# A change to a kernel

A Trainium2 kernel in Tile for eight cores. Each change is traced through the code before it is run; then its result is given, and at the end why.

## The inputs

From the reference program:

~~~python
D_MODEL = 1024
BATCH = 1
SEQ = 512
DEPTH = 1
ATTN_HEADS = 8
ATTN_HEAD_DIM = 64
ATTN_V_DIM = 2 * ATTN_HEAD_DIM
Q_BLOCK = 128
NUM_BUCKETS = 32
MAX_DISTANCE = 128
SSM_EXPAND = 2
SSM_D_INNER = SSM_EXPAND * D_MODEL
SSM_HEAD_DIM = 64
SSM_HEADS = SSM_D_INNER // SSM_HEAD_DIM
SSM_GROUPS = 4
SSM_HEADS_PER_GROUP = SSM_HEADS // SSM_GROUPS
SSM_STATE = 128
SSM_CONV = 4
SSM_CHUNK = 128
D_FF = 2816
FFN_CONV = 3
RMS_EPS = 1e-6
SUBLN_EPS = 1e-5
Q_COLS = ATTN_HEADS * 2 * ATTN_HEAD_DIM
K_COLS = ATTN_HEADS * 2 * ATTN_HEAD_DIM
V_COLS = ATTN_HEADS * ATTN_V_DIM
Z_COLS = SSM_D_INNER
BC_COLS = SSM_GROUPS * SSM_STATE
XBC_COLS = SSM_D_INNER + 2 * BC_COLS
DT_COLS = SSM_HEADS
GATE_COLS = 2 * D_MODEL
IN_COLS = Q_COLS + K_COLS + V_COLS + Z_COLS + XBC_COLS + DT_COLS + GATE_COLS
kernel_name = "hybrid_diffattn_mamba2_gated_convffn"
~~~

The reference program's inputs, by name, type and shape, before any split over the cores:

~~~text
x: bfloat16 [1, 512, 1024]
rel_bias: bfloat16 [32, 8]
norm_mix_g: bfloat16 [1, 1024]
w_in: bfloat16 [1, 1024, 10272]
q_norm_g: bfloat16 [1, 64]
k_norm_g: bfloat16 [1, 64]
lambda_q1: bfloat16 [1, 64]
lambda_k1: bfloat16 [1, 64]
lambda_q2: bfloat16 [1, 64]
lambda_k2: bfloat16 [1, 64]
attn_subln_g: bfloat16 [1, 128]
conv_ssm_w: bfloat16 [1, 4, 3072]
conv_ssm_b: bfloat16 [1, 3072]
dt_bias: bfloat16 [1, 32]
a_log: bfloat16 [1, 32]
d_skip: bfloat16 [1, 32]
ssm_norm_g: bfloat16 [1, 2048]
w_proj_attn: bfloat16 [1, 1024, 1024]
w_proj_ssm: bfloat16 [1, 2048, 1024]
w_out: bfloat16 [1, 1024, 1024]
norm_ffn_g: bfloat16 [1, 1024]
w_up: bfloat16 [1, 1024, 5632]
conv_ffn_w: bfloat16 [1, 3, 5632]
conv_ffn_b: bfloat16 [1, 5632]
w_down: bfloat16 [1, 2816, 1024]
~~~

## The kernel

This version passes the check below. Parts that the changes do not touch are left out, as marked.

~~~python
import ml_dtypes
import numpy as np
import concourse.bass as bass
from concourse import mybir
BF = mybir.dt.bfloat16
FH = mybir.dt.float16
F32 = mybir.dt.float32
A = mybir.ActivationFunctionType
OP = mybir.AluOpType
AX = mybir.AxisListType
ET = mybir.EngineType
GR = [list(range(8))]
def input_shard_spec():
    return {}
def _bucket(n):
    n = np.maximum(n, 0)
    nf = np.maximum(n, 1).astype(np.float32)
    large = 16 + (np.log(nf / np.float32(16)) / np.float32(np.log(128 / 16)) * np.float32(16)).astype(np.int32)
    return np.where(n < 16, n, np.minimum(large, 31))
def _consts():
    p = np.arange(128)
    eye = np.eye(128)
# ... lines 23 to 42 left out
def kernel(tc, ins, outs):
# ... lines 44 to 50 left out
    V, S, G, T, D = nc.vector, nc.scalar, nc.gpsimd, nc.tensor, nc.sync
    with tc.sbuf_pool(name="sb", bufs=1) as sb, tc.psum_pool(name="ps", bufs=6) as pp, \
            tc.tile_pool(name="dr", bufs=1, space=bass.MemoryType.DRAM) as dp, \
            tc.manual_schedule(engines={ET.PE, ET.Activation, ET.DVE, ET.SP}):
        TAGS = {}
        for tag, n, names in (
            ("t8a", 1, "hT oall"), ("dg4", 1, "dcw dfw"), ("wpa", 1, "wpa wdm0"), ("wpsA", 1, "wpsA wdm1"), ("wpsB", 1, "wpsB wdm2"),
            ("wxs", 1, "wxs everyA"), ("wz", 1, "wz everyB"),
            ("f2", 3, "qr kr orr acc am cf cfB cfC"), ("pad", 4, "padxs0 padxs1 padB padC up0 up1 up2 up3 up4 up5"),
            ("s1", 5, "qsq ksq osq ysq0 ysq1 dec0 dec1 dec2 dec3 yos0 yos1 sg0 sg1 sg2 cc0 cc1"),
            ("at", 4, "at0 at1 at2 at3 gT0 gT1 gT2"), ("u0", 1, "xw"), ("u1", 1, "wvd x1"), ("u2", 1, "mix qn"), ("u3", 1, "mxT kn"), ("u4", 1, "h2 cvB"),
# ... lines 62 to 66 left out
        def st(shape, dt, name):
            if name in TAGS:
                return sb.tile(shape, dt, name=name, tag=TAGS[name][0], bufs=TAGS[name][1])
            return sb.tile(shape, dt, name=name)
        def ps(dt=F32, n=512):
            return pp.tile([128, n], dt, name="bank", tag="bank")
        def psl(n=512):
            return pp.tile([128, n], F32, name="bankL", tag="bankL", bufs=2)
        def mm(o, l, r, start, stop):
            T.matmul(o, l, r, start=start, stop=stop, skip_group_check=True)
        wtile = st([128, 512], BF, "wtile")
        V.memset(wtile[:], 0.0)
        def warm(n):
            p_ = ps()
            for _ in range(n):
                mm(p_[:], wtile[:, 0:128], wtile[:], True, True)
        xt = st([128, 4, 1024], BF, "xt")
        ident = st([128, 128], FH, "ident")
        cbf = st([128, 3, 128], BF, "cbf")
        pk0 = st([8, 128], BF, "pk0")
        D.dma_start(out=xt[:, 0, :], in_=ins["x"][0, 0:128, :])
        S.dma_start(out=xt[:, 1, :], in_=ins["x"][0, 128:256, :])
        D.dma_start(out=xt[:, 2, :], in_=ins["x"][0, 256:384, :])
        S.dma_start(out=xt[:, 3, :], in_=ins["x"][0, 384:512, :])
        S.preload_act_table_set("natural_log_exp_and_others")
        D.dma_start(out=ident[:], in_=idd[:, :])
        D.dma_start(out=cbf[:], in_=cbfd[:, :].rearrange("p (a b) -> p a b", a=3))
        D.dma_start(out=pk0[:], in_=ins["norm_mix_g"][0].rearrange("(k p) -> k p", p=128))
        identb, trib, lowb = [cbf[:, i, :] for i in range(3)]
        oht = st([33, 384], FH, "oht")
        D.dma_start(out=oht[:], in_=ohd[:, :])
        relc = st([33, 1], BF, "relc")
        V.memset(relc[32:33, :], 1.0)
        D.dma_start(out=relc[0:32, :], in_=ins["rel_bias"][:, bass.ds(pid, 1)])
# ... lines 101 to 124 left out
        G.dma_start(out=dsk[:], in_=ins["d_skip"][0, bass.ds(pidg * 4, 4)].partition_broadcast(128))
        pf = st([4, 2, 352], BF, "pf")
        G.dma_start(out=pf[0:3, :, :], in_=ins["conv_ffn_w"][0].rearrange("t (h c) -> t h c", h=2)[:, :, bass.ds(pidg * 352, 352)])
        G.dma_start(out=pf[3:4, :, :], in_=ins["conv_ffn_b"].rearrange("t (h c) -> t h c", h=2)[:, :, bass.ds(pidg * 352, 352)])
        eps6 = st([128, 1], F32, "eps6")
        eps5 = st([128, 1], F32, "eps5")
# ... lines 131 to 149 left out
        def x_stats():
            for t2 in range(2):
                tt = slice(2 * t2, 2 * t2 + 2)
                for t in (2 * t2, 2 * t2 + 1):
                    S.activation(junk[:], xt[:, t, 0:512], A.Square, accum_out=ssx[:, 0, t:t + 1])
                    V.scalar_tensor_tensor(junk2[:], xt[:, t, 512:1024], 1.0, xt[:, t, 512:1024], OP.mult, OP.mult,
                                           accum_out=ssx[:, 1, t:t + 1])
                V.tensor_tensor(ssx[:, 0, tt], ssx[:, 0, tt], ssx[:, 1, tt], OP.add)
                S.activation(rstd[:, tt], ssx[:, 0, tt], A.Ln, scale=1.0 / 1024, bias=eps6[:])
                S.activation(rstd[:, tt], rstd[:, tt], A.Exp, scale=-0.5)
            for t in range(4):
                V.tensor_scalar(diag[:, t, :], ident[:], rstd[:, t:t + 1], None, OP.mult)
        win = ins["w_in"][0]
        def wload(name, c0, n, tile=None, sl=None, np_=2):
            t_ = tile if tile is not None else st([128, 8, n], BF, name)
            dst = t_[:] if sl is None else t_[:, :, sl[0]:sl[1]]
            kn_ = 8 // np_
            for kh in range(np_):
                D.dma_start(out=dst[:, kh * kn_:kh * kn_ + kn_, :], in_=win[kh * kn_ * 128:(kh + 1) * kn_ * 128, c0].rearrange("(k p) c -> p k c", p=128))
            return t_
# ... lines 170 to 173 left out
        wload("wdt", bass.ds(pid * 4 + 8192, 4), 4, wvd, (128, 132), np_=1)
        warm(8)
        g0p = psl(n=8)
        mm(g0p[:, 0:8], pk0[:], identb[0:8, 0:8], True, True)
        g0 = st([128, 8], F32, "g0")
        fp = psl(n=384)
        mm(fp[:, 0:384], relc[:].to_broadcast([33, 128]), oht[:], True, True)
        fv = st([128, 384], FH, "fv")
        x_stats()
        V.tensor_copy(g0[:], g0p[:])
        V.tensor_copy(fv[:], fp[:, 0:384])
        fdr = dp.tile([128, 384], FH, name="fdr")
        D.dma_start(out=fdr[:, :], in_=fv[:])
# ... lines 187 to 190 left out
        D.dma_start(out=tb[:], in_=fdr[:, :].flatten()[127:127 + 128 * 383].rearrange("(q w) -> q w", w=383)[:, 0:256])
        wz = wload("wz", bass.ds(pid * 256 + 3072, 256), 256)
        wg = st([128, 8, 2, 128], BF, "wg")
        for q in range(2):
            D.dma_start(out=wg[:, :, q, :], in_=win[:, bass.ds(pid * 128 + 8224 + q * 1024, 128)].rearrange("(k p) c -> p k c", p=128))
        sel16 = st([128, 2, 2, 128], FH, "sel16")
        D.dma_start(out=sel16[:], in_=s16d[:, :].rearrange("p (a b c) -> p a b c", a=2, b=2))
        sel32 = st([128, 2, 128], F32, "sel32")
        D.dma_start(out=sel32[:], in_=s32d[:, :].rearrange("p (a b) -> p a b", a=2))
        wpa = st([128, 8, 1024], BF, "wpa")
        wpad = ins["w_proj_attn"][0].rearrange("(k p) c -> p k c", p=128)
        for i in range(4):
            D.dma_start(out=wpa[:, 2 * i:2 * i + 2, :], in_=wpad[:, 2 * i:2 * i + 2, :])
        wps = [st([128, 8, 1024], BF, "wps" + c) for c in "AB"]
        wpsd = ins["w_proj_ssm"][0].rearrange("(k p) c -> p k c", p=128)
        for i in range(8):
            D.dma_start(out=wps[i // 4][:, 2 * (i % 4):2 * (i % 4) + 2, :], in_=wpsd[:, 2 * i:2 * i + 2, :])
        xr = st([128, 2, 256], BF, "xr")
        gfB = st([128, 256], BF, "gfB")
        for q4 in range(4):
            D.dma_start(out=xr[q4 * 32:q4 * 32 + 32],
                        in_=ins["x"][0, bass.ds(pid * 64, 64), q4 * 256:(q4 + 1) * 256].rearrange("(h t) c -> t h c", h=2))
            D.dma_start(out=gfB[q4 * 32:q4 * 32 + 32, :],
                        in_=ins["norm_ffn_g"][0, q4 * 256:(q4 + 1) * 256].partition_broadcast(32))
        wod = ins["w_out"][0].rearrange("(j r q c) n -> r j c q n", j=2, r=4, q=4)
        wo = st([128, 2, 4, 1024], BF, "wo")
        MW = (128, 128, 96)
        wu = st([128, 8, 704], BF, "wu")
        scr = dp.tile([4, 2], BF, name="scr")
        wdv = ins["w_down"][0].rearrange("(r c) n -> c r n", c=352)
        wdm = []
        def load_wo(r):
            for j in range(2):
                D.dma_start(out=wo[r * 32:r * 32 + 32, j, :, :], in_=wod[r, j])
        for r in range(3):
            load_wo(r)
        def load_wu(hf, kh):
            D.dma_start(out=wu[:, 4 * kh:4 * kh + 4, hf * 352:(hf + 1) * 352],
                        in_=ins["w_up"][0][512 * kh:512 * kh + 512, bass.ds(pid * 352 + hf * 2816, 352)].rearrange("(k p) c -> p k c", p=128))
        def load_wd(m, rs=(0, 2, 4, 6)):
            if len(wdm) == m:
                wdm.append(st([128, 8, 1024], BF, "wdm%d" % m))
            for r in rs:
                D.dma_start(out=wdm[m][0:MW[m], r:r + 2, :], in_=wdv[m * 128:m * 128 + MW[m], r:r + 2, :])
        hT = st([128, 8, 512], FH, "hT")
        hp = [ps() for k in range(6)]
        for t in range(4):
            for k in range(6):
                mm(hp[k][:, t * 128:(t + 1) * 128], xt[:, t, k * 128:(k + 1) * 128], diag[:, t, :], True, True)
        for k in range(8):
            if k < 6:
                p_ = hp[k]
            else:
                p_ = ps()
                for t in range(4):
                    mm(p_[:, t * 128:(t + 1) * 128], xt[:, t, k * 128:(k + 1) * 128], diag[:, t, :], True, True)
            if k % 2 == 0:
                S.activation(hT[:, k, :], p_[:], A.Copy, scale=g0[:, k:k + 1])
            else:
                V.tensor_scalar(hT[:, k, :], p_[:], g0[:, k:k + 1], None, OP.mult)
        def proj_into(p_, w, c0):
            for k in range(8):
                mm(p_[:], w[:, k, c0:c0 + 128], hT[:, k, :], k == 0, k == 7)
            return p_
        def projT(w, c0):
            return proj_into(ps(), w, c0)
        qp = projT(wq, 0)
        qsq = st([128, 512], BF, "qsq")
        S.activation(qsq[:], qp[:], A.Square)
        pcp = psl(n=32)
        for m in range(4):
            mm(pcp[:, m * 8:m * 8 + 8], pk[:, m, :], identb[0:8, 0:8], True, True)
        pc = st([128, 4, 8], F32, "pc")
        V.tensor_copy(pc[:].rearrange("p a b -> p (a b)"), pcp[:, 0:32])
        gq8 = st([128, 1], F32, "gq8")
        V.tensor_scalar(gq8[:], pc[:, 0, 6:7], 0.125, None, OP.mult)
        gsub = st([128, 1], F32, "gsub")
        V.tensor_scalar(gsub[:], pc[:, 2, 5:6], 0.8, None, OP.mult)
        kp = projT(wk, 0)
        ksq = st([128, 512], BF, "ksq")
        S.activation(ksq[:], kp[:], A.Square)
        def qk_norm(nm, p_, sq, gcol):
            s_ = ps()
            mm(s_[:], blkb[:], sq[:], True, True)
            r_ = st([128, 512], F32, nm + "r")
            S.activation(r_[:], s_[:], A.Ln, bias=eps6[:])
            S.activation(r_[:], r_[:], A.Exp, scale=-0.5)
            o_ = st([128, 512], FH, nm + "n")
            V.scalar_tensor_tensor(o_[:], p_[:], gcol, r_[:], OP.mult, OP.mult)
            return o_
        vrow = st([128, 4, 128], FH, "vrow")
        dtr = st([128, 4, 4], F32, "dtr")
        def v_part(t2):
            p_ = ps(n=264)
            for tt in range(2):
                t = t2 * 2 + tt
                for k in range(8):
                    mm(p_[:, tt * 132:tt * 132 + 132], hT[:, k, t * 128:(t + 1) * 128], wvd[:, k, :], k == 0, k == 7)
            pv = p_[:].rearrange("p (t c) -> p t c", t=2)
            V.tensor_tensor(dtr[:, 2 * t2:2 * t2 + 2, :], pv[:, :, 128:132], dtb[:].unsqueeze(1).to_broadcast([128, 2, 4]), OP.add)
            return pv
        vp0 = v_part(0)
# ... lines 293 to 302 left out
        S.activation(dta[:], dta[:], A.Exp)
        S.activation(dta[:], dta[:], A.Ln, bias=1.0)
        dt = st([128, 16], F32, "dt")
        V.scalar_tensor_tensor(dt[:], dtrf, 0.0, dta[:], OP.max, OP.add)
        adt = st([128, 4, 4], F32, "adt")
        V.scalar_tensor_tensor(adt[:], dt[:].rearrange("p (c h) -> p c h", c=4), -1.0,
# ... lines 309 to 311 left out
        for h in range(4):
            for c in range(4):
                G.tensor_scalar(wall[:, h, c, :], trib, adtf[:, c * 4 + h:c * 4 + h + 1], None, OP.mult)
        xpad, xc, cf = {}, {}, {}
        def pad_evac(nm, p_, on_act):
            xp = st([128, 516], BF, "pad" + nm)
            G.memset(xp[:, 0:4], 0.0)
            if on_act:
                S.activation(xp[:, 4:516], p_[:], A.Copy)
            else:
                V.tensor_copy(xp[:, 4:516], p_[:])
            xpad[nm] = xp
        def conv_head(m, nm, p_):
            pad_evac(nm, p_, True)
            f_ = st([128, 512], F32, "cf" + nm)
            S.activation(f_[:], p_[:], A.Identity, scale=pc[:, m, 3:4], bias=pc[:, m, 4:5])
            cf[nm] = f_
        def conv_taps(m, nm):
            f_ = cf[nm]
            for tap in range(3):
                V.scalar_tensor_tensor(f_[:], xpad[nm][:, 1 + tap:513 + tap], pc[:, m, tap:tap + 1], f_[:], OP.mult, OP.add)
        dcw = st([128, 8, 128], BF, "dcw")
        def conv_diag(m):
            for i in range(4 * m, 4 * m + 4):
                V.tensor_scalar(dcw[:, i, :], identb, pc[:, i // 4, i % 4:i % 4 + 1], None, OP.mult)
        dgd = st([128, 2, 128], BF, "dgd")
        dcol = st([128, 2], F32, "dcol")
        for hh in range(2):
            G.tensor_copy(dcol[hh * 64:hh * 64 + 64, :], dsk[hh * 64:hh * 64 + 64, hh:4:2])
        for j in range(2):
            G.tensor_scalar(dgd[:, j, :], identb, dcol[:, j:j + 1], None, OP.mult)
        Pm, rr, sms, mxs = {}, {}, {}, {}
        def scores_mm(i):
            w_ = (i + 1) * 128
            b0 = max(w_ - 256, 0)
            sp = []
            for m in range(2):
                s_ = ps()
                mm(s_[:, 0:w_], qn[64 * m:64 * m + 64, i * 128:(i + 1) * 128], kn[64 * m:64 * m + 64, 0:w_], True, False)
                mm(s_[:, b0:w_], ident[:], tb[:, 256 - (w_ - b0):256], False, True)
                sp.append(s_)
            return sp
        def softmax(i, sp):
            w_ = (i + 1) * 128
            sms[i] = st([128, 2], F32, "sm%d" % i)
            mxs[i] = st([128, 2], F32, "mx%d" % i)
            Pm[i] = []
            for m in range(2):
                V.tensor_reduce(mxs[i][:, m:m + 1], sp[m][:, 0:w_], AX.X, OP.max, negate=True)
                p_ = st([128, w_], FH, "P%d%d" % (i, m))
                S.activation(p_[:], sp[m][:, 0:w_], A.Exp, bias=mxs[i][:, m:m + 1], accum_out=sms[i][:, m:m + 1])
                Pm[i].append(p_)
        def softdiag(i):
            r_ = st([128, 2], F32, "rs%d" % i)
            V.reciprocal(r_[:], sms[i][:])
            V.tensor_tensor(r_[:, 1:2], r_[:, 1:2], nlam[:], OP.mult)
            dg = st([128, 2, 128], FH, "dg%d" % i)
            for m in range(2):
                V.tensor_scalar(dg[:, m, :], ident[:], r_[:, m:m + 1], None, OP.mult)
            rr[i] = dg
        dec, E_ = [], []
        def seg_dec(h):
            s_ = ps()
            mm(s_[:], lowb, wall[:, h].rearrange("p c t -> p (c t)"), True, True)
            d_ = st([128, 512], BF, "dec%d" % h)
            S.activation(d_[:], s_[:], A.Exp)
            dec.append(d_)
        zs, zg, ats, atp = {}, {}, {}, {}
        def conv_mm(m, nm):
            c_ = ps()
            for tap in range(4):
                mm(c_[:], dcw[:, 4 * m + tap, :], xpad[nm][:, 1 + tap:513 + tap], tap == 0, tap == 3)
            return c_
        def conv_act(m, nm, c_):
            o_ = st([128, 512], BF, "cv" + nm)
            if c_ is None:
                S.activation(o_[:], cf[nm][:], A.Silu)
            else:
                S.activation(o_[:], c_[:], A.Silu, bias=pc[:, m, 4:5])
            xc[nm] = o_
        def att_a(i):
            atp[i] = ps()
            for j in range(i + 1):
                sl = slice(j * 128, (j + 1) * 128)
                mm(atp[i][:, sl], Pm[i][0][:, sl], rr[i][:, 0, :], True, False)
                mm(atp[i][:, sl], Pm[i][1][:, sl], rr[i][:, 1, :], False, True)
        def att_evac(i, on_act=False):
            at = st([128, 512], FH, "at%d" % i)
            (S.copy if on_act else V.tensor_copy)(at[:, 0:(i + 1) * 128], atp[i][:, 0:(i + 1) * 128])
            ats[i] = at
        def att_o(i):
            for j in range(i + 1):
                mm(oT[:, i * 128:(i + 1) * 128], vrow[:, j, :], ats[i][:, j * 128:(j + 1) * 128], j == 0, j == i)
        def z_act(j):
            zs[j] = st([128, 512], BF, "zs%d" % j)
            S.activation(zs[j][:], zp[j][:], A.Silu)
        def z_gain(j):
            zg[j] = st([128, 512], BF, "zg%d" % j)
            S.activation(zg[j][:], zs[j][:], A.Copy, scale=pc[:, j, 5:6])
# ... lines 411 to 442 left out
        V.tensor_tensor(ex[:, 0:12], ltb[:, 16:28], ltb[:, 0:12], OP.subtract)
        V.tensor_tensor(ex[:, 12:20], ex[:, 0:8], ltb[:, 20:28], OP.add)
        V.tensor_tensor(ex[:, 20:24], ex[:, 12:16], ltb[:, 24:28], OP.add)
        S.activation(ex[:], ex[:], A.Exp)
        xs1p = projT(wxs, 128)
# ... lines 448 to 456 left out
        att_a(2)
        att_evac(2, True)
        pad_evac("xs1", xs1p, False)
        seg_dec(1)
        conv_diag(0)
        zp = [proj_into(psl(), wz, 0)]
        conv_diag(1)
        oT = psl()
        seg_dec(2)
        att_a(1)
# ... lines 467 to 476 left out
        def E_mm(j):
            s_ = ps()
            for hh in range(2):
                mm(s_[hh * 64:hh * 64 + 64, :], onesb[:, 0:64], wall[:, 2 * j + hh].rearrange("p c t -> p (c t)"), True, True)
            e_ = st([128, 384], BF, "E%d" % j)
            S.activation(e_[:], s_[:, 128:512], A.Exp)
            E_.append(e_)
        E_mm(0)
        onp = ps()
        mm(onp[:], o128b[:], osq[:], True, True)
        orr = st([128, 512], F32, "orr")
        S.activation(orr[:], onp[:], A.Ln, bias=eps5[:])
        S.activation(orr[:], orr[:], A.Exp, scale=-0.5)
        E_mm(1)
        S.preload_act_table_set("silu_and_others")
        conv_taps(3, "C")
        a2o = st([128, 8, 192], BF, "a2o")
        gp = []
        def gates_mm(s8s):
            for s8 in s8s:
                if s8 % 4 == 0:
                    gp.append(ps())
                s4 = s8 % 4
                for k in range(8):
                    for q in range(2):
                        mm(gp[-1][q * 64:q * 64 + 64, s4 * 128:(s4 + 1) * 128], hT[:, k, s8 * 64:s8 * 64 + 64],
                           wg[:, k, :, q * 64:q * 64 + 64], k == 0, k == 7)
        gs = {}
        def gates_act(sh):
            gs[sh] = st([128, 512], FH, "gs%d" % sh)
            S.activation(gs[sh][:], gp[sh][:], A.Tanh, scale=0.5)
        def gates_perm(sh):
            p_ = ps()
            gv = gs[sh][:].rearrange("p (s b c) -> p b s c", b=2, c=32)
            for H in range(2):
                for b in range(2):
                    mm(p_[:, 256 * H:256 * H + 256], sel16[:, H, b], gv[:, b], b == 0, b == 1)
            o_ = g2o[:, 4 * sh:4 * sh + 4, :].rearrange("p s (h f) -> p h s f", h=2)
            i_ = p_[:].rearrange("p (h s f) -> p h s f", h=2, s=4)
            for H in range(2):
                if sh:
                    V.tensor_scalar(o_[:, H], i_[:, H], 0.5, 0.5, OP.mult, OP.add)
                else:
                    S.activation(o_[:, H], i_[:, H], A.Identity, scale=0.5, bias=half[:])
        for j in range(2):
            cx = conv_mm(j, "xs%d" % j)
            conv_act(j, "xs%d" % j, cx)
        zp.append(proj_into(ps(), wz, 128))
        conv_act(2, "B", None)
        conv_act(3, "C", None)
        BT, CT = xc["B"], xc["C"]
        xrp = pp.tile([128, 16, 64], BF, name="bank", tag="bank")
        xrf = xrp[:].rearrange("p a b -> p (a b)")
        for c in range(4):
            for j in range(2):
                T.transpose(xrf[:, c * 256 + j * 128:c * 256 + j * 128 + 128], xc["xs%d" % j][:, c * 128:(c + 1) * 128], identb)
        xrow = st([128, 8, 64], BF, "xrow")
        S.copy(xrow[:], xrp[:, 0:8, :])
        xdt = st([128, 16, 64], BF, "xdt")
        xw = st([128, 24, 64], BF, "xw")
# ... lines 537 to 545 left out
        for j in range(4):
            n = 512 - 128 * j
            c_ = ps()
            mm(c_[:, 0:n], BT[:, j * 128:(j + 1) * 128], CT[:, j * 128:512], True, True)
            V.tensor_tensor(cbd[:, j, :], c_[:, 0:128], trib, OP.mult)
            if j < 3:
                o_ = st([128, 384], BF, "cbo%d" % j)
                S.copy(o_[:, 0:n - 128], c_[:, 128:n])
                cbo.append(o_)
        gates_mm((0, 1))
        z_act(0)
        Mh = [None] * 4
        cbf_ = cbd[:].rearrange("p c t -> p (c t)")
        def m_mul(h):
            Mh[h] = st([128, 512], BF, "M%d" % h)
            (G if h == 3 else V).tensor_tensor(Mh[h][:], dec[h][:], cbf_, OP.mult)
        m_mul(3)
        m_mul(0)
# ... lines 564 to 567 left out
        slot = {(0, 1): 0, (1, 2): 1, (2, 3): 2, (0, 2): 3, (1, 3): 4, (0, 3): 5}
        yos, yd = [], []
        for j in range(2):
            yo = ps()
            for i in range(1, 4):
                for jj in range(i):
                    sl_ = slot[(jj, i)]
                    mm(yo[:, i * 128:(i + 1) * 128], xw[:, sl_ * 4 + 2 * j:sl_ * 4 + 2 * j + 2, :].rearrange("p a b -> p (a b)"),
                       cbo[jj][:, (i - jj - 1) * 128:(i - jj) * 128], jj == 0, jj == i - 1)
            yos_ = st([128, 384], BF, "yos%d" % j)
            V.tensor_tensor(yos_[:], yo[:, 128:512], E_[j][:], OP.mult)
            yos.append(yos_)
            if j == 0:
                m_mul(2)
        for j in range(2):
            d_ = psl()
            mm(d_[:], dgd[:, j, :], xc["xs%d" % j][:], True, False)
            for hh in range(2):
                for c in range(4):
                    mm(d_[hh * 64:hh * 64 + 64, c * 128:(c + 1) * 128], xdt[:, c * 4 + 2 * j + hh, :],
                       Mh[2 * j + hh][:, c * 128:(c + 1) * 128], False, False)
            mm(d_[:, 128:512], identb, yos[j][:], False, True)
            yd.append(d_)
            V.tensor_tensor(a2o[:, :, 64 + 64 * j:128 + 64 * j], d_[:].rearrange("p (s t) -> p s t", s=8),
                            zg[j][:].rearrange("p (s t) -> p s t", s=8), OP.mult)
        gates_mm((2, 3))
        gates_act(0)
        g2o = st([128, 8, 128], BF, "g2o")
        D.dma_start(out=scr[3:4, :], in_=a2o[0:1, 7, 190:192])
        load_wo(3)
        a2i = st([128, 8, 192], BF, "a2i")
        with tc.collective(replica_groups=GR, shared_outs=[a2i[:]], sems=1) as cc:
            (rv,) = cc.sems
            inc = cc.remote_dma_broadcast_einops(a2i[:], a2o[:], remote_sem=rv, rearrange="R p S f -> S p R f")
            cc.wait_inc(rv, inc, acquire=[a2i[:]])
        gates_mm((4, 5, 6, 7))
        sqs = []
        for j in range(2):
            y_ = st([128, 512], BF, "y%d" % j)
            V.tensor_tensor(y_[:], yd[j][:], zs[j][:], OP.mult)
            q_ = st([128, 512], BF, "ysq%d" % j)
            S.activation(q_[:], y_[:], A.Square)
            sqs.append(q_)
        gates_act(1)
        gates_perm(0)
        statp = psl(n=8)
        for s8 in range(8):
            for j in range(2):
                for q in range(2):
                    mm(statp[q * 64:q * 64 + 64, s8:s8 + 1], sqs[j][:, s8 * 64:s8 * 64 + 64], onesb[:, 0:1], j == 0, j == 1)
        st2o = st([128, 8, 2], BF, "st2o")
        V.tensor_copy(st2o[:, :, 0:1], statp[:, 0:8].unsqueeze(2))
        V.tensor_tensor(st2o[:, :, 1:2], statp[:, 0:8].unsqueeze(2), st2o[:, :, 0:1], OP.subtract)
        S.preload_act_table_set("natural_log_exp_and_others")
        wpsv = [w[:].rearrange("p k (r q c) -> p k q r c", r=8, q=4) for w in wps]
        wpav = wpa[:].rearrange("p k (r q c) -> p k q r c", r=8, q=4)
        r8 = lambda ap: ap.rearrange("p (r c) -> p r c", r=8)
        sst = st([128, 4], F32, "sst")
        rg = st([128, 2, 4], F32, "rg")
        acc = st([128, 2, 256], F32, "acc")
        am = st([128, 2, 256], F32, "am")
        mix = st([128, 2, 256], BF, "mix")
        mxT = st([128, 2, 2, 128], BF, "mxT")
        x1 = st([128, 2, 256], F32, "x1")
        ss1 = st([128, 2], F32, "ss1")
        r1 = st([128, 2], F32, "r1")
        h2 = st([128, 2, 256], FH, "h2")
        pat, pg, mT, wop, p2s, hTp, mine, every = {}, {}, {}, {}, {}, {}, {}, {}
        ts = [slice(0, 32), slice(32, 64)]
        def attn_mm(H):
            pat[H] = ps(n=256)
            for R in range(8):
                for q in range(4):
                    mm(pat[H][q * 32:q * 32 + 32, :], a2i[:, R, 32 * H:32 * H + 32], wpav[:, R, q], R == 0, R == 7)
        def ssm_mm(H, g):
            pg[H, g] = ps(n=256)
            for kk in range(4):
                R, j = 2 * g + kk // 2, kk % 2
                c0 = 64 + 64 * j + 32 * H
                for q in range(4):
                    mm(pg[H, g][q * 32:q * 32 + 32, :], a2i[:, R, c0:c0 + 32], wpsv[g // 2][:, 4 * (g % 2) + kk, q], kk == 0, kk == 3)
        def am_v(H):
            V.tensor_tensor(r8(am[:, H]), r8(pat[H][:]), g2v[:, H, 0], OP.mult)
        def ssm_v(H, g):
            if g == 0:
                V.tensor_scalar(acc[:, H], pg[H, g][:], rg[:, H, 0:1], None, OP.mult)
            else:
                V.scalar_tensor_tensor(acc[:, H], pg[H, g][:], rg[:, H, g:g + 1], acc[:, H], OP.mult, OP.add)
        def mix_v(H):
            V.tensor_tensor(r8(acc[:, H]), r8(acc[:, H]), g2v[:, H, 1], OP.mult)
            V.tensor_tensor(mix[:, H], am[:, H], acc[:, H], OP.add)
        def mix_T(H):
            mT[H] = pp.tile([128, 2, 128], BF, name="bank", tag="bank")
            for j in range(2):
                T.transpose(mT[H][:, j, :], mix[:, H, j * 128:(j + 1) * 128], identb)
            S.copy(mxT[:, H], mT[H][:])
        def out_mm(H):
            wop[H] = ps(n=256)
            n = 0
            for j in range(2):
                for kq in range(4):
                    for q in range(4):
                        mm(wop[H][q * 32:q * 32 + 32, :], mxT[:, H, j, kq * 32:kq * 32 + 32],
                           wo[:, j, kq, q * 256:(q + 1) * 256], n == 0, n == 7)
                    n += 1
        def x1_v(H):
            V.tensor_tensor(x1[:, H], wop[H][:], xr[:, H], OP.add)
            S.activation(junk[:, 256 * H:256 * H + 256], x1[:, H], A.Square, accum_out=ss1[:, H:H + 1])
        def nrm(H):
            p2s[H] = ps(n=2)
            mm(p2s[H][:, 0:1], pair32, ss1[:, H:H + 1], True, True)
            S.activation(r1[:, H:H + 1], p2s[H][:, 0:1], A.Ln, bias=eps6[:])
            S.activation(r1[:, H:H + 1], r1[:, H:H + 1], A.Exp, scale=-0.5)
        def h2_v(H):
            V.scalar_tensor_tensor(h2[:, H], x1[:, H], r1[:, H:H + 1], gfB[:], OP.mult, OP.mult)
        def h2_T(H):
            hTp[H] = pp.tile([128, 2, 128], FH, name="bank", tag="bank")
            for j in range(2):
                T.transpose(hTp[H][:, j, :], h2[:, H, j * 128:(j + 1) * 128], ident[:])
            mn = st([128, 4, 2, 32], FH, "mine" + "AB"[H])
            S.copy(mn[:].rearrange("p q j t -> p j q t"), hTp[H][:].rearrange("p j (q t) -> p j q t", q=4))
            mine[H] = mn
            every[H] = st([128, 8, 8, 32], FH, "every" + "AB"[H])
            with tc.collective(replica_groups=GR, shared_outs=[every[H][:]], sems=1) as cc:
                (rv,) = cc.sems
                inc = cc.remote_dma_broadcast_einops(every[H][:].rearrange("p r k t -> p r (k t)"), mn[:].rearrange("p q j t -> p (q j t)"),
                                                     remote_sem=rv, repeat="R p f -> S p R f")
                cc.wait_inc(rv, inc, acquire=[every[H][:]])
        gates_perm(1)
        attn_mm(0)
        g2i = st([128, 8, 128], BF, "g2i")
        st2i = st([128, 8, 2], BF, "st2i")
        with tc.collective(replica_groups=GR, shared_outs=[st2i[:], g2i[:]], sems=2) as cc:
            i0 = cc.remote_dma_broadcast_einops(st2i[:], st2o[:],
                                                remote_sem=cc.sems[0], rearrange="R p S f -> S p R f")
            i1 = cc.remote_dma_broadcast_einops(g2i[:], g2o[:], remote_sem=cc.sems[1], rearrange="R p S f -> S p R f")
            cc.wait_inc(cc.sems[0], i0, acquire=[st2i[:]])
            cc.wait_inc(cc.sems[1], i1, acquire=[g2i[:]])
        g2v = g2i[:].rearrange("p r (h g c) -> p h g r c", h=2, g=2)
        D.dma_start(out=scr[0:1, :], in_=g2o[0:1, 7, 126:128])
        for kh in range(2):
            for hf in range(2):
                load_wu(hf, kh)
        load_wd(0, (0, 2))
        V.tensor_reduce(sst[:], st2i[:].rearrange("p (g b) e -> p g b e", b=2), AX.XY, OP.add)
        ssm_mm(0, 0)
        rgp = psl(n=8)
        for H in range(2):
            mm(rgp[:, 4 * H:4 * H + 4], sel32[:, H], sst[:], True, True)
        rgf = rg[:].rearrange("p h g -> p (h g)")
        S.activation(rgf, rgp[:, 0:8], A.Ln, bias=eps5[:])
        S.activation(rgf, rgf, A.Exp, scale=-0.5)
        ssm_v(0, 0)
        ssm_mm(0, 1)
        ssm_v(0, 1)
        ssm_mm(0, 2)
        ssm_v(0, 2)
        am_v(0)
        ssm_mm(0, 3)
        ssm_v(0, 3)
        mix_v(0)
        attn_mm(1)
        ssm_mm(1, 0)
        ssm_v(1, 0)
        mix_T(0)
        am_v(1)
        ssm_mm(1, 1)
        ssm_v(1, 1)
        out_mm(0)
        ssm_mm(1, 2)
        x1_v(0)
        ssm_v(1, 2)
        warm(1)
        nrm(0)
        ssm_mm(1, 3)
        ssm_v(1, 3)
        h2_v(0)
        V.tensor_tensor(r8(acc[:, 1]), r8(acc[:, 1]), g2v[:, 1, 1], OP.mult)
        V.tensor_tensor(mix[:, 1], am[:, 1], acc[:, 1], OP.add)
        h2_T(0)
        D.dma_start(out=scr[1:2, :], in_=mine[0][0:1, 0, 0, 0:2].bitcast(BF))
        load_wd(0, (4,))
        mix_T(1)
        warm(2)
        out_mm(1)
        x1_v(1)
        warm(2)
        nrm(1)
        h2_v(1)
        warm(2)
        h2_T(1)
        S.preload_act_table_set("silu_and_others")
        D.dma_start(out=scr[2:3, :], in_=mine[1][0:1, 0, 0, 0:2].bitcast(BF))
        load_wd(0, (6,))
        load_wd(1)
        load_wd(2)
        pfp = psl(n=32)
        V.memset(pfp[:], 0.0)
        for r in range(6):
            m = r % 3
            mm(pfp[0:MW[m], 4 * r:4 * r + 4], pf[:, r // 3, m * 128:m * 128 + MW[m]], identb[0:4, 0:4], True, True)
        pfc = st([128, 32], F32, "pfc")
        V.tensor_copy(pfc[:], pfp[:])
        dfw = st([128, 6, 128], BF, "dfw")
        for hf in range(2):
            for tap in range(3):
                c = 4 * (3 * hf + 2) + tap
                V.tensor_scalar(dfw[:, hf * 3 + tap, :], identb, pfc[:, c:c + 1], None, OP.mult)
        gT = [st([128, 512], BF, "gT%d" % m) for m in range(3)]
        gi = [st([128, 8, 64], BF, "gi%d" % m) for m in range(3)]
        V.memset(gT[2][96:128, :], 0.0)
        def exch3(m):
            with tc.collective(replica_groups=GR, shared_outs=[gi[m][:]], sems=1) as cc:
                (rv,) = cc.sems
                inc = cc.remote_dma_broadcast_einops(gi[m][:], gT[m][:].rearrange("p (s t) -> p s t", s=8), remote_sem=rv,
                                                     rearrange="R p S f -> S p R f")
                cc.wait_inc(rv, inc, acquire=[gi[m][:]])
        sgs, ups, upp, upf = {}, {}, {}, {}
        def up_part(r, i):
            hf, m = r // 3, r % 3
            M = MW[m]
            if i == 0:
                upp[r] = ps()
            o_ = upp[r][0:M, :].rearrange("p (r h t) -> p h r t", r=8, h=2)[:, i]
            for k in range(8):
                mm(o_, wu[:, k, hf * 352 + m * 128:hf * 352 + m * 128 + M], every[i][:, :, k, :], k == 0, k == 7)
        def up_evac(r):
            M = MW[r % 3]
            up = st([128, 514], BF, "up%d" % r)
            V.memset(up[:, 0:2], 0.0)
            S.copy(up[0:M, 2:514], upp[r][0:M, :])
            ups[r] = up
            if r != 5:
                upf[r] = st([128, 512], F32, "cf")
                S.activation(upf[r][0:M, :], upp[r][0:M, :], A.Identity, scale=pfc[0:M, 4 * r + 2:4 * r + 3],
                             bias=pfc[0:M, 4 * r + 3:4 * r + 4])
        def conv_dve(r):
            hf, m = r // 3, r % 3
            M = MW[m]
            u, f_ = ups[r], upf[r]
            V.scalar_tensor_tensor(f_[0:M, :], u[0:M, 0:512], pfc[0:M, 4 * r:4 * r + 1], f_[0:M, :], OP.mult, OP.add)
            if hf == 0:
                V.scalar_tensor_tensor(f_[0:M, :], u[0:M, 1:513], pfc[0:M, 4 * r + 1:4 * r + 2], f_[0:M, :], OP.mult, OP.add)
                sg = st([128, 512], BF, "sg%d" % m)
                S.activation(sg[0:M, :], f_[0:M, :], A.Silu)
                sgs[m] = sg
            else:
                c_ = st([128, 512], BF, "cc%d" % hf)
                V.scalar_tensor_tensor(c_[0:M, :], u[0:M, 1:513], pfc[0:M, 4 * r + 1:4 * r + 2], f_[0:M, :], OP.mult, OP.add)
                V.tensor_tensor(gT[m][0:M, :], c_[0:M, :], sgs[m][0:M, :], OP.mult)
        def conv_pe(r):
            hf, m = r // 3, r % 3
            M = MW[m]
            c_ = ps()
            for tap in range(3):
                mm(c_[0:M, :], dfw[0:M, hf * 3 + tap, 0:M], ups[r][0:M, tap:tap + 512], tap == 0, tap == 2)
            if hf == 0:
                sg = st([128, 512], BF, "sg%d" % m)
                S.activation(sg[0:M, :], c_[0:M, :], A.Silu, bias=pfc[0:M, 4 * r + 3:4 * r + 4])
                sgs[m] = sg
            else:
                V.scalar_tensor_tensor(gT[m][0:M, :], c_[0:M, :], pfc[0:M, 4 * r + 3:4 * r + 4], sgs[m][0:M, :], OP.add, OP.mult)
        up_part(0, 0)
        up_part(3, 0)
        up_part(1, 0)
        up_part(4, 0)
        up_part(0, 1)
        up_evac(0)
        up_part(3, 1)
        up_evac(3)
        conv_dve(0)
        up_part(1, 1)
        up_evac(1)
        conv_dve(3)
        exch3(0)
        up_part(4, 1)
        up_evac(4)
        conv_dve(1)
        up_part(2, 0)
        up_part(2, 1)
        up_evac(2)
        conv_dve(4)
        exch3(1)
        up_part(5, 0)
        up_part(5, 1)
        up_evac(5)
        conv_dve(2)
        pd = [psl(n=256) for i in range(2)]
        def down(i, m):
            M = MW[m]
            for R in range(8):
                for q in range(4):
                    mm(pd[i][q * 32:q * 32 + 32, 0:256], gi[m][0:M, R, 32 * i:32 * i + 32], wdm[m][0:M, R, q * 256:q * 256 + 256],
                       m == 0 and R == 0, m == 2 and R == 7)
        down(0, 0)
        conv_pe(5)
        exch3(2)
        down(1, 0)
        down(0, 1)
        oall = st([128, 2, 8, 256], BF, "oall")
        ov = out[0].rearrange("(r h t) c -> h t r c", h=2, t=32)
        obs = []
        for i in range(2):
# ... lines 871 to 873 left out
            ob = st([128, 256], BF, "ob%d" % i)
            V.tensor_tensor(ob[:], pd[i][:, 0:256], x1[:, i], OP.add)
            obs.append(ob)
        with tc.collective(replica_groups=GR, shared_outs=[oall[:, 0], oall[:, 1]], sems=2) as cc:
            incs = [cc.remote_dma_broadcast_einops(oall[:, i], obs[i][:], remote_sem=cc.sems[i], repeat="R p f -> S p R f") for i in range(2)]
            for i in range(2):
                cc.wait_inc(cc.sems[i], incs[i], acquire=[oall[:, i]])
        for i in range(2):
            for q in range(4):
                D.dma_start(out=ov[i][:, :, q * 256:(q + 1) * 256], in_=oall[q * 32:q * 32 + 32, i])
~~~

## The check

Each version is built for the chip and then run in the instruction-level simulator with its race detector on. The run must end, and the outputs must be finite and agree with the reference within bounds. A version can fail by a data race, a semaphore race, a deadlock, NaN or inf, wrong values, a read of memory that it has not written, or a refusal by the build. The simulator fills memory that was never written with NaN and refuses most reads of bytes that still belong to an earlier tile. Tile gives a tile its slot at its first write; tiles of one tag take their slots in the order in which the code first writes them, while other ready work may be reordered; a deadlock over slots is found when the kernel is built.

## Change 1, to the kernel above

~~~diff
--- before.py
+++ after.py
@@ -216,7 +216,7 @@
         wo = st([128, 2, 4, 1024], BF, "wo")
         MW = (128, 128, 96)
         wu = st([128, 8, 704], BF, "wu")
-        scr = dp.tile([4, 2], BF, name="scr")
+        scr = dp.tile([5, 2], BF, name="scr")
         wdv = ins["w_down"][0].rearrange("(r c) n -> c r n", c=352)
         wdm = []
         def load_wo(r):
@@ -600,7 +600,73 @@
             (rv,) = cc.sems
             inc = cc.remote_dma_broadcast_einops(a2i[:], a2o[:], remote_sem=rv, rearrange="R p S f -> S p R f")
             cc.wait_inc(rv, inc, acquire=[a2i[:]])
-        gates_mm((4, 5, 6, 7))
+        pfp = psl(n=32)
+        V.memset(pfp[:], 0.0)
+        for r in range(6):
+            m = r % 3
+            mm(pfp[0:MW[m], 4 * r:4 * r + 4], pf[:, r // 3, m * 128:m * 128 + MW[m]], identb[0:4, 0:4], True, True)
+        pfc = st([128, 32], F32, "pfc")
+        V.tensor_copy(pfc[:], pfp[:])
+        dfw = st([128, 6, 128], BF, "dfw")
+        for hf in range(2):
+            for tap in range(3):
+                c = 4 * (3 * hf + 2) + tap
+                V.tensor_scalar(dfw[:, hf * 3 + tap, :], identb, pfc[:, c:c + 1], None, OP.mult)
+        gT = [st([128, 512], BF, "gT%d" % m) for m in range(3)]
+        gi = [st([128, 8, 64], BF, "gi%d" % m) for m in range(3)]
+        V.memset(gT[2][96:128, :], 0.0)
+        def exch3(m):
+            with tc.collective(replica_groups=GR, shared_outs=[gi[m][:]], sems=1) as cc:
+                (rv,) = cc.sems
+                inc = cc.remote_dma_broadcast_einops(gi[m][:], gT[m][:].rearrange("p (s t) -> p s t", s=8), remote_sem=rv,
+                                                     rearrange="R p S f -> S p R f")
+                cc.wait_inc(rv, inc, acquire=[gi[m][:]])
+        sgs, ups, upp, upf = {}, {}, {}, {}
+        def up_part(r, i, ks=range(8)):
+            hf, m = r // 3, r % 3
+            M = MW[m]
+            if i == 0 and ks[0] == 0:
+                upp[r] = ps()
+            o_ = upp[r][0:M, :].rearrange("p (r h t) -> p h r t", r=8, h=2)[:, i]
+            for k in ks:
+                mm(o_, wu[:, k, hf * 352 + m * 128:hf * 352 + m * 128 + M], every[i][:, :, k, :], k == 0, k == 7)
+        def up_evac(r):
+            M = MW[r % 3]
+            up = st([128, 514], BF, "up%d" % r)
+            V.memset(up[:, 0:2], 0.0)
+            S.copy(up[0:M, 2:514], upp[r][0:M, :])
+            ups[r] = up
+            if r != 5:
+                upf[r] = st([128, 512], F32, "cf")
+                S.activation(upf[r][0:M, :], upp[r][0:M, :], A.Identity, scale=pfc[0:M, 4 * r + 2:4 * r + 3],
+                             bias=pfc[0:M, 4 * r + 3:4 * r + 4])
+        def conv_dve(r):
+            hf, m = r // 3, r % 3
+            M = MW[m]
+            u, f_ = ups[r], upf[r]
+            V.scalar_tensor_tensor(f_[0:M, :], u[0:M, 0:512], pfc[0:M, 4 * r:4 * r + 1], f_[0:M, :], OP.mult, OP.add)
+            if hf == 0:
+                V.scalar_tensor_tensor(f_[0:M, :], u[0:M, 1:513], pfc[0:M, 4 * r + 1:4 * r + 2], f_[0:M, :], OP.mult, OP.add)
+                sg = st([128, 512], BF, "sg%d" % m)
+                S.activation(sg[0:M, :], f_[0:M, :], A.Silu)
+                sgs[m] = sg
+            else:
+                c_ = st([128, 512], BF, "cc%d" % hf)
+                V.scalar_tensor_tensor(c_[0:M, :], u[0:M, 1:513], pfc[0:M, 4 * r + 1:4 * r + 2], f_[0:M, :], OP.mult, OP.add)
+                V.tensor_tensor(gT[m][0:M, :], c_[0:M, :], sgs[m][0:M, :], OP.mult)
+        def conv_pe(r):
+            hf, m = r // 3, r % 3
+            M = MW[m]
+            c_ = ps()
+            for tap in range(3):
+                mm(c_[0:M, :], dfw[0:M, hf * 3 + tap, 0:M], ups[r][0:M, tap:tap + 512], tap == 0, tap == 2)
+            if hf == 0:
+                sg = st([128, 512], BF, "sg%d" % m)
+                S.activation(sg[0:M, :], c_[0:M, :], A.Silu, bias=pfc[0:M, 4 * r + 3:4 * r + 4])
+                sgs[m] = sg
+            else:
+                V.scalar_tensor_tensor(gT[m][0:M, :], c_[0:M, :], pfc[0:M, 4 * r + 3:4 * r + 4], sgs[m][0:M, :], OP.add, OP.mult)
+        gates_mm((4, 5, 6))
         sqs = []
         for j in range(2):
             y_ = st([128, 512], BF, "y%d" % j)
@@ -608,16 +674,17 @@
             q_ = st([128, 512], BF, "ysq%d" % j)
             S.activation(q_[:], y_[:], A.Square)
             sqs.append(q_)
-        gates_act(1)
-        gates_perm(0)
         statp = psl(n=8)
         for s8 in range(8):
             for j in range(2):
                 for q in range(2):
                     mm(statp[q * 64:q * 64 + 64, s8:s8 + 1], sqs[j][:, s8 * 64:s8 * 64 + 64], onesb[:, 0:1], j == 0, j == 1)
+        gates_mm((7,))
         st2o = st([128, 8, 2], BF, "st2o")
         V.tensor_copy(st2o[:, :, 0:1], statp[:, 0:8].unsqueeze(2))
         V.tensor_tensor(st2o[:, :, 1:2], statp[:, 0:8].unsqueeze(2), st2o[:, :, 0:1], OP.subtract)
+        gates_act(1)
+        gates_perm(0)
         S.preload_act_table_set("natural_log_exp_and_others")
         wpsv = [w[:].rearrange("p k (r q c) -> p k q r c", r=8, q=4) for w in wps]
         wpav = wpa[:].rearrange("p k (r q c) -> p k q r c", r=8, q=4)
@@ -710,13 +777,13 @@
                 load_wu(hf, kh)
         load_wd(0, (0, 2))
         V.tensor_reduce(sst[:], st2i[:].rearrange("p (g b) e -> p g b e", b=2), AX.XY, OP.add)
-        ssm_mm(0, 0)
         rgp = psl(n=8)
         for H in range(2):
             mm(rgp[:, 4 * H:4 * H + 4], sel32[:, H], sst[:], True, True)
         rgf = rg[:].rearrange("p h g -> p (h g)")
         S.activation(rgf, rgp[:, 0:8], A.Ln, bias=eps5[:])
         S.activation(rgf, rgf, A.Exp, scale=-0.5)
+        ssm_mm(0, 0)
         ssm_v(0, 0)
         ssm_mm(0, 1)
         ssm_v(0, 1)
@@ -737,97 +804,28 @@
         ssm_mm(1, 2)
         x1_v(0)
         ssm_v(1, 2)
-        warm(1)
         nrm(0)
         ssm_mm(1, 3)
+        h2_v(0)
         ssm_v(1, 3)
-        h2_v(0)
         V.tensor_tensor(r8(acc[:, 1]), r8(acc[:, 1]), g2v[:, 1, 1], OP.mult)
+        h2_T(0)
         V.tensor_tensor(mix[:, 1], am[:, 1], acc[:, 1], OP.add)
-        h2_T(0)
         D.dma_start(out=scr[1:2, :], in_=mine[0][0:1, 0, 0, 0:2].bitcast(BF))
-        load_wd(0, (4,))
+        load_wd(0, (4, 6))
+        warm(1)
         mix_T(1)
         warm(2)
         out_mm(1)
         x1_v(1)
-        warm(2)
+        up_part(0, 0, range(0, 4))
         nrm(1)
         h2_v(1)
-        warm(2)
+        up_part(0, 0, range(4, 8))
         h2_T(1)
         S.preload_act_table_set("silu_and_others")
         D.dma_start(out=scr[2:3, :], in_=mine[1][0:1, 0, 0, 0:2].bitcast(BF))
-        load_wd(0, (6,))
         load_wd(1)
-        load_wd(2)
-        pfp = psl(n=32)
-        V.memset(pfp[:], 0.0)
-        for r in range(6):
-            m = r % 3
-            mm(pfp[0:MW[m], 4 * r:4 * r + 4], pf[:, r // 3, m * 128:m * 128 + MW[m]], identb[0:4, 0:4], True, True)
-        pfc = st([128, 32], F32, "pfc")
-        V.tensor_copy(pfc[:], pfp[:])
-        dfw = st([128, 6, 128], BF, "dfw")
-        for hf in range(2):
-            for tap in range(3):
-                c = 4 * (3 * hf + 2) + tap
-                V.tensor_scalar(dfw[:, hf * 3 + tap, :], identb, pfc[:, c:c + 1], None, OP.mult)
-        gT = [st([128, 512], BF, "gT%d" % m) for m in range(3)]
-        gi = [st([128, 8, 64], BF, "gi%d" % m) for m in range(3)]
-        V.memset(gT[2][96:128, :], 0.0)
-        def exch3(m):
-            with tc.collective(replica_groups=GR, shared_outs=[gi[m][:]], sems=1) as cc:
-                (rv,) = cc.sems
-                inc = cc.remote_dma_broadcast_einops(gi[m][:], gT[m][:].rearrange("p (s t) -> p s t", s=8), remote_sem=rv,
-                                                     rearrange="R p S f -> S p R f")
-                cc.wait_inc(rv, inc, acquire=[gi[m][:]])
-        sgs, ups, upp, upf = {}, {}, {}, {}
-        def up_part(r, i):
-            hf, m = r // 3, r % 3
-            M = MW[m]
-            if i == 0:
-                upp[r] = ps()
-            o_ = upp[r][0:M, :].rearrange("p (r h t) -> p h r t", r=8, h=2)[:, i]
-            for k in range(8):
-                mm(o_, wu[:, k, hf * 352 + m * 128:hf * 352 + m * 128 + M], every[i][:, :, k, :], k == 0, k == 7)
-        def up_evac(r):
-            M = MW[r % 3]
-            up = st([128, 514], BF, "up%d" % r)
-            V.memset(up[:, 0:2], 0.0)
-            S.copy(up[0:M, 2:514], upp[r][0:M, :])
-            ups[r] = up
-            if r != 5:
-                upf[r] = st([128, 512], F32, "cf")
-                S.activation(upf[r][0:M, :], upp[r][0:M, :], A.Identity, scale=pfc[0:M, 4 * r + 2:4 * r + 3],
-                             bias=pfc[0:M, 4 * r + 3:4 * r + 4])
-        def conv_dve(r):
-            hf, m = r // 3, r % 3
-            M = MW[m]
-            u, f_ = ups[r], upf[r]
-            V.scalar_tensor_tensor(f_[0:M, :], u[0:M, 0:512], pfc[0:M, 4 * r:4 * r + 1], f_[0:M, :], OP.mult, OP.add)
-            if hf == 0:
-                V.scalar_tensor_tensor(f_[0:M, :], u[0:M, 1:513], pfc[0:M, 4 * r + 1:4 * r + 2], f_[0:M, :], OP.mult, OP.add)
-                sg = st([128, 512], BF, "sg%d" % m)
-                S.activation(sg[0:M, :], f_[0:M, :], A.Silu)
-                sgs[m] = sg
-            else:
-                c_ = st([128, 512], BF, "cc%d" % hf)
-                V.scalar_tensor_tensor(c_[0:M, :], u[0:M, 1:513], pfc[0:M, 4 * r + 1:4 * r + 2], f_[0:M, :], OP.mult, OP.add)
-                V.tensor_tensor(gT[m][0:M, :], c_[0:M, :], sgs[m][0:M, :], OP.mult)
-        def conv_pe(r):
-            hf, m = r // 3, r % 3
-            M = MW[m]
-            c_ = ps()
-            for tap in range(3):
-                mm(c_[0:M, :], dfw[0:M, hf * 3 + tap, 0:M], ups[r][0:M, tap:tap + 512], tap == 0, tap == 2)
-            if hf == 0:
-                sg = st([128, 512], BF, "sg%d" % m)
-                S.activation(sg[0:M, :], c_[0:M, :], A.Silu, bias=pfc[0:M, 4 * r + 3:4 * r + 4])
-                sgs[m] = sg
-            else:
-                V.scalar_tensor_tensor(gT[m][0:M, :], c_[0:M, :], pfc[0:M, 4 * r + 3:4 * r + 4], sgs[m][0:M, :], OP.add, OP.mult)
-        up_part(0, 0)
         up_part(3, 0)
         up_part(1, 0)
         up_part(4, 0)
@@ -839,6 +837,8 @@
         up_part(1, 1)
         up_evac(1)
         conv_dve(3)
+        D.dma_start(out=scr[4:5, :], in_=gT[0][0:1, 510:512])
+        load_wd(2)
         exch3(0)
         up_part(4, 1)
         up_evac(4)
~~~

### Trace

1. The hunks in order.
 a. `scr` grows from `[4, 2]` to `[5, 2]` in DRAM.
 b. After the `a2i` collective, `gates_mm((4, 5, 6, 7))` makes way for `pfp = psl(n=32)`, its memset and six matmuls, `pfc` and `dfw`. The `gT`/`gi` tiles, a `gT[2]` memset and the FFN helpers follow, then `gates_mm((4, 5, 6))`. `up_part` gains `ks`.
 c. `gates_mm((7,))` goes after the `statp` matmuls; `gates_act(1)` and `gates_perm(0)` go after the `st2o` writes.
 d. `ssm_mm(0, 0)` goes after the `rg` activations.
 e. `h2_v(0)`, `h2_T(0)`, `warm(1)` and `load_wd(0, (4, 6))` shift; two `warm(2)` go; `up_part(0, 0)` is split around `nrm(1)`/`h2_v(1)`.
 f. The old pfp/helper block, `load_wd(0, (6,))` and `load_wd(2)` leave the later place.
 g. `scr[4:5]` is written from `gT[0]`, then `load_wd(2)`, before `exch3(0)`.

2. Hunk a and the scr write. Rows 0 to 3 were used by `g2o`, `mine[0]`, `mine[1]` and `a2o`; row 4 is new and in bounds for five rows. The source `gT[0][0:1, 510:512]` is two bf16 values, matching `[1, 2]` BF. `conv_dve(3)` has hf = 1, m = 0 and writes `gT[0][0:128, :]` by `V.tensor_tensor(gT[m][0:M, :], ...)` before that line. The bytes are written; closed.

3. Hunk b, operands. `pf` is loaded early by three GpSimd DMAs, rows 0:3 and 3:4, and `identb` much earlier, so both are defined before the new place. `pfp` is set to zero first, so partitions 96 to 127 of the m = 2 columns hold 0 when `pfc` copies all 128 rows. The matmuls write columns 4r to 4r+3, r = 0 to 5, columns 0 to 23 of 32, each with start True and no accumulation. The Trainium skill says a first matmul clears bits, not data, so earlier columns survive. Values are sound once the instructions run.

4. Hunk b, SBUF tags. `dfw` shares `dg4` (one slot) with `dcw`. The last reader of `dcw` is `conv_mm(1, ...)` in the `for j in range(2)` loop, code before this point on PE; its result goes through `conv_act`. The slot comes free without anything later. `gT` shares `at` with four slots: `at0` to `at3`, read by `att_o`, whose printed helper runs well before the `xrp` stage as far as lines show (some calls fall in left-out lines). The first `gT` write, `gT[2][96:128, :]`, asks for a slot that earlier PE work returns. No failure is shown there.

5. Hunk b, PSUM tag. `psl` reads `tag="bankL", bufs=2`. Who holds the two slots when `pfp` is first written? The last allocations before it are `zp[0]`, `oT`, and then, in the yd loop, `d_ = psl()` for j = 0 and j = 1. `zp[0]` is read by `z_act(0)` before that loop; the two `d_` tiles need both slots, so by their first writes `zp[0]` and `oT` have gone. After the loop slot contents are `yd[0]` and `yd[1]`.

6. When do those two end? Readers of `yd[j]` are two on DVE: the `a2o` multiply inside the loop, and `V.tensor_tensor(y_[:], yd[j][:], zs[j][:], OP.mult)` in the `sqs` loop. A slot is released only after all accessors. In the earlier version the next `psl` was `statp`, whose first write comes after both `y_` multiplies: at that time the count is 0 live plus 1. Then `rgp`, then `pfp`, never above two.

7. In the new order the sequence is: `a2o` multiplies, a2i collective, `V.memset(pfp[:], 0.0)`, six matmuls, `V.tensor_copy(pfc...)`, six `dfw` multiplies, `V.memset(gT[2]...)`, then `y_` for j = 0 and j = 1. Live `bankL` tiles at the memset: `yd[0]`, `yd[1]`, and `pfp` asks for a third of two. The memset must wait for the release of `yd[0]`, which waits for the `y_` multiply of j = 0.

8. Can that multiply run ahead of the memset? Both are on DVE. The kernel opens `tc.manual_schedule(engines={ET.PE, ET.Activation, ET.DVE, ET.SP})`, which lists DVE, so its queue is kept in code order; the freedom to reorder ready work would then be left to GpSimd. The Trainium skill's PSUM page also states that VectorE queues are strict FIFO, so the hardware does not let the multiply pass a waiting memset. The cycle is memset(pfp) → release of `yd[0]` → `y_` j = 0 → memset(pfp) on the same queue. No other engine can break it, since no other reader stands for the multiply.

9. Is there an escape by slot choice? `psl` uses its own tag, so the six `bank` slots cannot serve. `zp[1]` uses `ps()`, so it does not affect the count. The left-out lines 564 to 567 come before the yd loop and cannot release `yd`. The cycle stands.

10. Hunk c. `gates_mm((4, 5, 6))` appends a bank at s8 = 4 as `gp[1]`; s8 = 7 has 7 % 4 = 3, so it appends nothing and fills columns 384:512 of `gp[-1]`, still `gp[1]`. `gates_act(1)` reads after that. `gates_perm(0)` still comes after `gates_act(0)` and after `g2o` is created, and before the collective sends `g2o`. Right values.

11. Hunks d and e. `rgp` needs only `sst`, so `ssm_mm(0, 0)` may follow; `ssm_v(0, 0)` reads both after. `h2_v(0)` follows `nrm(0)`, and `mine[0]` is written in `h2_T(0)` before `scr[1:2]` reads it. `up_part(0, 0, range(0, 4))` has ks[0] = 0, creating `upp[0]`; the second call has ks[0] = 4 and keeps it. k = 0 starts and k = 7 stops, one group in its own bank, with `p2s[1]` and `hTp[1]` in other banks. PE waits for `every[0]`, sent after each core's `h2_T(0)`, which needs nothing later. Closed.

12. Hunks f and g. `load_wd(2)` reuses `wpsB`, last read by `ssm_mm(1, 3)`, earlier on PE; `wdm[2]` is first read by the m = 2 downs, after the load. `load_wd(0)` rows 0, 2, 4, 6 are all still loaded. Closed.

13. Weighing. Gates, scr, split accumulation and weight loads all close. One fault remains and does not depend on timing: the third `bankL` tile is first written on DVE ahead of the DVE instructions that free a slot. The remaining doubt is whether the manual schedule keeps DVE strictly in code order. The forecast is a slot deadlock, found when the kernel is built.

Verdict before the run: it deadlocks (chance of passing: 4 in 100).

### Result

The version deadlocked.

~~~text
concourse.bass_interp.DeadlockException: Deadlock detected!
Tile bankL_902 (needed by I-903, InstMemset from kernel.py::604) is waiting for a slot of tag 'bankL' (without tag= or offset=, a tile's tag is its name) of pool 'ps' (bufs=2); all of that tag's slots are held by bankL_834, bankL_846.
If the tiles on a line above must be live at the same time, raise bufs= for their tag or give some of them another tag.
Core 0, ins I-904, InstMatmult from kernel.py::76 deadlocked waiting for instruction I-903, InstMemset from kernel.py::604 to complete in instruction I-904
Core 0, ins I-905, InstMatmult from kernel.py::76 deadlocked waiting for instruction I-903, InstMemset from kernel.py::604 to complete in instruction I-905
Core 0, ins I-905, InstMatmult from kernel.py::76 deadlocked waiting for instruction I-904, InstMatmult from kernel.py::76 to start in instruction I-905
Core 0, ins I-906, InstMatmult from kernel.py::76 deadlocked waiting for instruction I-904, InstMatmult from kernel.py::76 to start in instruction I-906
Core 0, ins I-907, InstMatmult from kernel.py::76 deadlocked waiting for instruction I-904, InstMatmult from kernels/tile_own_b03ecae2
~~~

## Trying a fix

Step 7 of the trace found this fault. The message's bankL_902 is `pfp`, asked for by I-903, the memset at kernel.py::604; the holders bankL_834 and bankL_846 are `yd[0]` and `yd[1]`, each kept by its `y_` multiply, later in the DVE queue. The last line is cut.

~~~diff
--- before.py
+++ after.py
@@ -601,4 +601,11 @@
             inc = cc.remote_dma_broadcast_einops(a2i[:], a2o[:], remote_sem=rv, rearrange="R p S f -> S p R f")
             cc.wait_inc(rv, inc, acquire=[a2i[:]])
+        sqs = []
+        for j in range(2):
+            y_ = st([128, 512], BF, "y%d" % j)
+            V.tensor_tensor(y_[:], yd[j][:], zs[j][:], OP.mult)
+            q_ = st([128, 512], BF, "ysq%d" % j)
+            S.activation(q_[:], y_[:], A.Square)
+            sqs.append(q_)
         pfp = psl(n=32)
         V.memset(pfp[:], 0.0)
@@ -668,11 +675,4 @@
                 V.scalar_tensor_tensor(gT[m][0:M, :], c_[0:M, :], pfc[0:M, 4 * r + 3:4 * r + 4], sgs[m][0:M, :], OP.add, OP.mult)
         gates_mm((4, 5, 6))
-        sqs = []
-        for j in range(2):
-            y_ = st([128, 512], BF, "y%d" % j)
-            V.tensor_tensor(y_[:], yd[j][:], zs[j][:], OP.mult)
-            q_ = st([128, 512], BF, "ysq%d" % j)
-            S.activation(q_[:], y_[:], A.Square)
-            sqs.append(q_)
         statp = psl(n=8)
         for s8 in range(8):
~~~

Both `y_` multiplies now precede the memset on DVE, so both `yd` slots come free; `pfp` and `statp` take the two, and `rgp` follows once `pfc` is copied. The `y_` and `ysq` tiles regain their old order before `pfc`, `dfw` and `gT`. No tile is added. The remaining risk is a second fault that the build stop hid, in the split `up_part` or in tags of left-out lines; the printed counts show none. Chance of passing: 88 in 100.

The patched version passed the check.

The run confirms that with both `y_` multiplies ahead of `V.memset(pfp[:], 0.0)` the build and the check complete; the patched version was not run on a chip. The patch cures the fault and keeps every move of change 1.

## Why change 1 failed

The deciding rule, that a tile takes its slot at its first write, is stated in the check; the slot count comes from `tag="bankL", bufs=2` in the code. Under it, when every slot of the tag is held and the engine keeps code order, a first write must not stand ahead, on its own engine's queue, of every reader that could free a slot.

In the kernel that passed, the `pfp` block stood after both `y_` multiplies, so the same lines could get a slot.

On a chip. The build stops while the instructions are being ordered, so no program exists and nothing reaches a chip.

The trace in hindsight. Steps 5 to 9 decided it, and they hold.

Step 3 is false in "three GpSimd DMAs": the printed code loads `pf` with two, one for rows 0:3 and one for 3:4; both row ranges are still covered, so nothing else in the step changes. Step 11 says "`rgp` needs only `sst`"; its matmuls also read `sel32`, loaded long before, so the conclusion stands.

Step 4 rested partly on left-out lines for `att_o`. Step 13's doubt whether DVE keeps code order is settled by the result: the memset was not overtaken. The patched version, which keeps the other moves of steps 10 to 12, passes the check with them together; no run tested one of them alone.

To carry over. When a block that allocates a PSUM tile is moved earlier under a manual schedule, count the tiles of its tag still live there. If they fill all the slots, check that at least one of them can be released without waiting for the block's first write. Its remaining accesses must not stand behind that write on the same engine, nor depend on it through another engine.
